# Signalling of finished output tiles from two engines to the store queue in the combine stage

A Trainium2 kernel in raw Bass, reviewed for correctness before it was run.

## The reference

~~~python
import math
import jax, jax.numpy as jnp
from jax import lax
import numpy as np
D_MODEL = 1024
BATCH = 1
SEQ = 512
DEPTH = 1
DEC_BATCH = 1
DEC_SEQ = 32
PAST_LEN = 512
CHUNK = 64
GDN_HEADS = 8
GDN_DK = 128
GDN_DV = 128
GDN_DIM = GDN_HEADS * GDN_DK
GDN_VDIM = GDN_HEADS * GDN_DV
QKV_DIM = 2 * GDN_DIM + GDN_VDIM
CONV_W = 4
LRU_WIDTH = D_MODEL
LRU_BLOCKS = 8
LRU_BW = LRU_WIDTH // LRU_BLOCKS
LRU_C = 8.0
V_END = QKV_DIM
Z_END = V_END + GDN_VDIM
B_END = Z_END + GDN_HEADS
A_END = B_END + GDN_HEADS
LX_END = A_END + LRU_WIDTH
IN_DIM = LX_END + LRU_WIDTH
MIX_DIM = GDN_VDIM + LRU_WIDTH
N_EXPERTS = 64
TOP_K = 8
N_GROUPS = 8
TOPK_GROUPS = 4
EXPERT_FF = 256
SHARED_FF = 256
ROUTED_SCALE = 2.5
MOE_BLOCK = 128
DN_ALPHA = (2.0 * DEPTH) ** 0.25
DN_BETA = (8.0 * DEPTH) ** -0.25
LN_EPS = 1e-5
RMS_EPS = 1e-6
kernel_name = 'hybrid_gdn_rglru_moe_stream_step'
def layer_norm(x, g, b):
    xf = x.astype(jnp.float32)
    mu = jnp.mean(xf, -1, keepdims=True)
    xc = xf - mu
    var = jnp.mean(xc * xc, -1, keepdims=True)
    return (xc * lax.rsqrt(var + LN_EPS) * g + b).astype(x.dtype)
def l2norm(t):
    return t * lax.rsqrt(jnp.sum(t * t, -1, keepdims=True) + 1e-6)
def causal_dwconv(x, buf, w, b=None):
    T = x.shape[1]
    xp = jnp.concatenate([buf.astype(x.dtype), x], axis=1)
    out = xp[:, 0:T] * w[0]
    for j in range(1, CONV_W):
        out = out + xp[:, j:j + T] * w[j]
    if b is not None:
        out = out + b
    return out, xp[:, T:]
def gdn_chunked(q, k, v, beta, g, s0, chunk):
    bsz, T, H, dk = q.shape
    dv = v.shape[-1]
    n = T // chunk
    def blocks(t):
        t = t.reshape((bsz, n, chunk, H) + t.shape[3:])
        return jnp.moveaxis(t, 3, 1)
    q, k, v, beta, g = blocks(q), blocks(k), blocks(v), blocks(beta), blocks(g)
    g = jnp.cumsum(g, axis=-1)
    causal = jnp.tril(jnp.ones((chunk, chunk), bool))
    strict = jnp.tril(jnp.ones((chunk, chunk), bool), -1)
    decay = jnp.exp(jnp.where(causal, g[..., :, None] - g[..., None, :], -jnp.inf))
    k_beta = k * beta[..., None]
    lower = jnp.where(strict, jnp.einsum('bhnid,bhnjd->bhnij', k_beta, k) * decay, 0.0)
    m = lower + jnp.eye(chunk, dtype=lower.dtype)
    rhs = jnp.concatenate([v * beta[..., None], k_beta * jnp.exp(g)[..., None]], -1)
    sol = lax.linalg.triangular_solve(m, rhs, left_side=True, lower=True, unit_diagonal=True)
    u, w = sol[..., :dv], sol[..., dv:]
    qk = jnp.einsum('bhnid,bhnjd->bhnij', q, k) * decay
    g_last = g[..., -1]
    q_dec = q * jnp.exp(g)[..., None]
    k_dec = k * jnp.exp(g_last[..., None] - g)[..., None]
    def step(s, inp):
        u_c, w_c, qk_c, qd_c, kd_c, gl_c = inp
        v_new = u_c - jnp.einsum('bhcd,bhde->bhce', w_c, s)
        o_c = jnp.einsum('bhcd,bhde->bhce', qd_c, s) + jnp.einsum('bhij,bhje->bhie', qk_c, v_new)
        s = s * jnp.exp(gl_c)[..., None, None] + jnp.einsum('bhcd,bhce->bhde', kd_c, v_new)
        return s, o_c
    xs = tuple(jnp.moveaxis(t, 2, 0) for t in (u, w, qk, q_dec, k_dec, g_last))
    s_fin, o = lax.scan(step, s0, xs)
    o = jnp.moveaxis(jnp.moveaxis(o, 0, 2), 1, 3).reshape(bsz, T, H, dv)
    return o, s_fin
def _lin_combine(e1, e2):
    a1, b1 = e1
    a2, b2 = e2
    return a1 * a2, a2 * b1 + b2
def route(x2, router_w, router_bias):
    T = x2.shape[0]
    scores = jax.nn.sigmoid((x2 @ router_w).astype(jnp.float32))
    biased = scores + router_bias.astype(jnp.float32)
    grp = biased.reshape(T, N_GROUPS, N_EXPERTS // N_GROUPS)
    grp_score = lax.top_k(grp, 2)[0].sum(-1)
    _, gidx = lax.top_k(grp_score, TOPK_GROUPS)
    gmask = jax.nn.one_hot(gidx, N_GROUPS).sum(-2) > 0
    emask = jnp.repeat(gmask, N_EXPERTS // N_GROUPS, axis=-1)
    _, idx = lax.top_k(jnp.where(emask, biased, -jnp.inf), TOP_K)
    gw = jnp.take_along_axis(scores, idx, -1)
    gw = gw / jnp.sum(gw, -1, keepdims=True) * ROUTED_SCALE
    return idx, gw
def routed_experts(x2, idx, gw, w_gate, w_up, w_down):
    T, D = x2.shape
    A = T * TOP_K
    n_blocks = (A + N_EXPERTS * (MOE_BLOCK - 1)) // MOE_BLOCK + 1
    flat_e = idx.reshape(A)
    order = jnp.argsort(flat_e)
    e_sorted = flat_e[order]
    counts = jnp.bincount(flat_e, length=N_EXPERTS)
    padded = (counts + MOE_BLOCK - 1) // MOE_BLOCK * MOE_BLOCK
    pad_end = jnp.cumsum(padded)
    pad_start = pad_end - padded
    start = jnp.cumsum(counts) - counts
    dest = pad_start[e_sorted] + jnp.arange(A) - start[e_sorted]
    row_tok = jnp.full((n_blocks * MOE_BLOCK,), T, jnp.int32).at[dest].set((order // TOP_K).astype(jnp.int32))
    row_gate = jnp.zeros((n_blocks * MOE_BLOCK,), jnp.float32).at[dest].set(gw.reshape(A)[order])
    blk_e = jnp.minimum(jnp.searchsorted(pad_end, jnp.arange(n_blocks) * MOE_BLOCK, side='right'), N_EXPERTS - 1)
    x_pad = jnp.concatenate([x2, jnp.zeros((1, D), x2.dtype)], 0)
    def one_block(args):
        rows, gates, e = args
        xb = x_pad[rows]
        h = jax.nn.silu(xb @ w_gate[e]) * (xb @ w_up[e])
        return (h @ w_down[e]) * gates[:, None].astype(xb.dtype)
    ys = lax.map(one_block, (row_tok.reshape(n_blocks, MOE_BLOCK), row_gate.reshape(n_blocks, MOE_BLOCK), blk_e))
    return jax.ops.segment_sum(ys.reshape(-1, D), row_tok, num_segments=T + 1)[:T]
def hybrid_layer(x, gdn_buf, s0, lru_buf, h0, start_pos, gdn_chunk,
                 w_in, gdn_conv_w, gdn_a_log, gdn_dt_bias, gdn_norm_w,
                 lru_conv_w, lru_conv_b, lru_wa, lru_ba, lru_wx, lru_bx, lru_lambda,
                 w_out, ln1_g, ln1_b, router_w, router_bias,
                 exp_w_gate, exp_w_up, exp_w_down, sh_w_gate, sh_w_up, sh_w_down, ln2_g, ln2_b):
    f32 = jnp.float32
    bsz, T, _ = x.shape
    proj = x @ w_in
    qkv_raw, z, b_raw, a_raw, lx, ly = jnp.split(proj, [V_END, Z_END, B_END, A_END, LX_END], axis=-1)
    qkv, gdn_buf_new = causal_dwconv(qkv_raw, gdn_buf, gdn_conv_w)
    qkv = jax.nn.silu(qkv.astype(f32))
    q, k, v = jnp.split(qkv, [GDN_DIM, 2 * GDN_DIM], axis=-1)
    q = l2norm(q.reshape(bsz, T, GDN_HEADS, GDN_DK)) * (GDN_DK ** -0.5)
    k = l2norm(k.reshape(bsz, T, GDN_HEADS, GDN_DK))
    v = v.reshape(bsz, T, GDN_HEADS, GDN_DV)
    beta = jax.nn.sigmoid(b_raw.astype(f32))
    g = -jnp.exp(gdn_a_log.astype(f32)) * jax.nn.softplus(a_raw.astype(f32) + gdn_dt_bias.astype(f32))
    o, s_new = gdn_chunked(q, k, v, beta, g, s0.astype(f32), gdn_chunk)
    o = o * lax.rsqrt(jnp.mean(o * o, -1, keepdims=True) + RMS_EPS) * gdn_norm_w.astype(f32)
    o = o * jax.nn.silu(z.astype(f32).reshape(bsz, T, GDN_HEADS, GDN_DV))
    o = o.reshape(bsz, T, GDN_VDIM)
    xc, lru_buf_new = causal_dwconv(lx, lru_buf, lru_conv_w, lru_conv_b)
    xc = xc.astype(f32)
    xb = xc.reshape(bsz, T, LRU_BLOCKS, LRU_BW)
    r = jax.nn.sigmoid(jnp.einsum('btki,kij->btkj', xb, lru_wa.astype(f32)).reshape(bsz, T, LRU_WIDTH) + lru_ba.astype(f32))
    i = jax.nn.sigmoid(jnp.einsum('btki,kij->btkj', xb, lru_wx.astype(f32)).reshape(bsz, T, LRU_WIDTH) + lru_bx.astype(f32))
    log_a = LRU_C * r * jax.nn.log_sigmoid(lru_lambda.astype(f32))
    a = jnp.exp(log_a)
    mult = jnp.sqrt(-jnp.expm1(2.0 * log_a))
    pos = start_pos + jnp.arange(T)
    mult = jnp.where((pos == 0)[None, :, None], 1.0, mult)
    bt = mult * i * xc
    bt = bt.at[:, 0].add(a[:, 0] * h0.astype(f32))
    _, h = lax.associative_scan(_lin_combine, (a, bt), axis=1)
    h_new = h[:, -1]
    lru_out = h * jax.nn.gelu(ly.astype(f32))
    mix = jnp.concatenate([o, lru_out], -1).astype(x.dtype) @ w_out
    h1 = layer_norm(DN_ALPHA * x + mix, ln1_g, ln1_b)
    x2 = h1.reshape(-1, D_MODEL)
    idx, gw = route(x2, router_w, router_bias)
    shared = (jax.nn.silu(x2 @ sh_w_gate) * (x2 @ sh_w_up)) @ sh_w_down
    ffn = shared + routed_experts(x2, idx, gw, exp_w_gate, exp_w_up, exp_w_down).astype(shared.dtype)
    y = layer_norm(DN_ALPHA * h1 + ffn.reshape(h1.shape), ln2_g, ln2_b)
    dt = x.dtype
    return y, gdn_buf_new.astype(dt), s_new.astype(dt), lru_buf_new.astype(dt), h_new.astype(dt)
def setup_inputs(seed: int = 0) -> dict:
    key = jax.random.key(seed)
    ks = jax.random.split(key, 40)
    f32 = jnp.float32
    L = DEPTH
    def nrm(k, shape, scale):
        return jax.random.normal(k, shape, f32) * scale
    dt = jnp.exp(jax.random.uniform(ks[10], (L, GDN_HEADS), f32, math.log(1e-3), math.log(1e-1)))
    s_lam = jax.random.uniform(ks[15], (L, LRU_WIDTH), f32, 0.9, 0.999) ** (1.0 / LRU_C)
    return {
        'x_prompt': nrm(ks[0], (BATCH, SEQ, D_MODEL), 1.0),
        'x_sample': nrm(ks[1], (DEC_BATCH, DEC_SEQ, D_MODEL), 1.0),
        'state_gdn_conv': nrm(ks[2], (L, DEC_BATCH, CONV_W - 1, QKV_DIM), 1.0),
        'state_gdn': nrm(ks[3], (L, DEC_BATCH, GDN_HEADS, GDN_DK, GDN_DV), 0.5),
        'state_lru_conv': nrm(ks[4], (L, DEC_BATCH, CONV_W - 1, LRU_WIDTH), 1.0),
        'state_lru': nrm(ks[5], (L, DEC_BATCH, LRU_WIDTH), 1.0),
        'w_in': nrm(ks[6], (L, D_MODEL, IN_DIM), D_MODEL ** -0.5),
        'gdn_conv_w': nrm(ks[7], (L, CONV_W, QKV_DIM), CONV_W ** -0.5),
        'gdn_a_log': jnp.log(jax.random.uniform(ks[8], (L, GDN_HEADS), f32, 1.0, 16.0)),
        'gdn_dt_bias': dt + jnp.log(-jnp.expm1(-dt)),
        'gdn_norm_w': 1.0 + nrm(ks[9], (L, GDN_DV), 0.02),
        'lru_conv_w': nrm(ks[11], (L, CONV_W, LRU_WIDTH), CONV_W ** -0.5),
        'lru_conv_b': nrm(ks[12], (L, LRU_WIDTH), 0.02),
        'lru_wa': nrm(ks[13], (L, LRU_BLOCKS, LRU_BW, LRU_BW), LRU_BW ** -0.5),
        'lru_ba': nrm(ks[14], (L, LRU_WIDTH), 0.02),
        'lru_wx': nrm(ks[16], (L, LRU_BLOCKS, LRU_BW, LRU_BW), LRU_BW ** -0.5),
        'lru_bx': nrm(ks[17], (L, LRU_WIDTH), 0.02),
        'lru_lambda': jnp.log(s_lam) - jnp.log1p(-s_lam),
        'w_out': nrm(ks[18], (L, MIX_DIM, D_MODEL), MIX_DIM ** -0.5 * DN_BETA),
        'ln1_g': 1.0 + nrm(ks[19], (L, D_MODEL), 0.02),
        'ln1_b': nrm(ks[20], (L, D_MODEL), 0.02),
        'router_w': nrm(ks[21], (L, D_MODEL, N_EXPERTS), D_MODEL ** -0.5),
        'router_bias': nrm(ks[22], (L, N_EXPERTS), 0.01),
        'exp_w_gate': nrm(ks[23], (L, N_EXPERTS, D_MODEL, EXPERT_FF), D_MODEL ** -0.5),
        'exp_w_up': nrm(ks[24], (L, N_EXPERTS, D_MODEL, EXPERT_FF), D_MODEL ** -0.5),
        'exp_w_down': nrm(ks[25], (L, N_EXPERTS, EXPERT_FF, D_MODEL), EXPERT_FF ** -0.5 * DN_BETA),
        'sh_w_gate': nrm(ks[26], (L, D_MODEL, SHARED_FF), D_MODEL ** -0.5),
        'sh_w_up': nrm(ks[27], (L, D_MODEL, SHARED_FF), D_MODEL ** -0.5),
        'sh_w_down': nrm(ks[28], (L, SHARED_FF, D_MODEL), SHARED_FF ** -0.5 * DN_BETA),
        'ln2_g': 1.0 + nrm(ks[29], (L, D_MODEL), 0.02),
        'ln2_b': nrm(ks[30], (L, D_MODEL), 0.02),
    }
def reference(x_prompt, x_sample, state_gdn_conv, state_gdn, state_lru_conv, state_lru,
              w_in, gdn_conv_w, gdn_a_log, gdn_dt_bias, gdn_norm_w,
              lru_conv_w, lru_conv_b, lru_wa, lru_ba, lru_wx, lru_bx, lru_lambda,
              w_out, ln1_g, ln1_b, router_w, router_bias,
              exp_w_gate, exp_w_up, exp_w_down, sh_w_gate, sh_w_up, sh_w_down, ln2_g, ln2_b):
    yp, ys = x_prompt, x_sample
    bp = x_prompt.shape[0]
    gc_p, gs_p, lc_p, ls_p = [], [], [], []
    gc_s, gs_s, lc_s, ls_s = [], [], [], []
    for l in range(DEPTH):
        lw = (w_in[l], gdn_conv_w[l], gdn_a_log[l], gdn_dt_bias[l], gdn_norm_w[l],
              lru_conv_w[l], lru_conv_b[l], lru_wa[l], lru_ba[l], lru_wx[l], lru_bx[l], lru_lambda[l],
              w_out[l], ln1_g[l], ln1_b[l], router_w[l], router_bias[l],
              exp_w_gate[l], exp_w_up[l], exp_w_down[l], sh_w_gate[l], sh_w_up[l], sh_w_down[l],
              ln2_g[l], ln2_b[l])
        yp, a1, a2, a3, a4 = hybrid_layer(
            yp,
            jnp.zeros((bp, CONV_W - 1, QKV_DIM), yp.dtype),
            jnp.zeros((bp, GDN_HEADS, GDN_DK, GDN_DV), jnp.float32),
            jnp.zeros((bp, CONV_W - 1, LRU_WIDTH), yp.dtype),
            jnp.zeros((bp, LRU_WIDTH), jnp.float32),
            0, CHUNK, *lw)
        gc_p.append(a1); gs_p.append(a2); lc_p.append(a3); ls_p.append(a4)
        ys, b1, b2, b3, b4 = hybrid_layer(
            ys, state_gdn_conv[l], state_gdn[l], state_lru_conv[l], state_lru[l],
            PAST_LEN, ys.shape[1], *lw)
        gc_s.append(b1); gs_s.append(b2); lc_s.append(b3); ls_s.append(b4)
    return (yp, ys,
            jnp.stack(gc_p, 0), jnp.stack(gs_p, 0), jnp.stack(lc_p, 0), jnp.stack(ls_p, 0),
            jnp.stack(gc_s, 0), jnp.stack(gs_s, 0), jnp.stack(lc_s, 0), jnp.stack(ls_s, 0))
_drawn_inputs = setup_inputs
def setup_inputs(seed=0):
    import zlib
    import numpy as np
    out = dict(_drawn_inputs(seed))
    spreads = {}
    factors = {'gdn_norm_w': 2.821, 'lru_ba': 8.0, 'lru_bx': 7.56, 'ln2_g': 2.914, 'ln2_b': 2.769}
    for name, (base, spread) in spreads.items():
        noise = np.random.default_rng([zlib.crc32(name.encode()), seed]).standard_normal(out[name].shape)
        drawn = base * np.exp(spread * noise) if base else spread * noise
        out[name] = __import__('jax').numpy.asarray(drawn.astype(out[name].dtype))
    for name, factor in factors.items():
        out[name] = (out[name] * factor).astype(out[name].dtype)
    return out
~~~

## The kernel before

This version failed with a semaphore race:

~~~text
SemaphoreRace: DVE (I-13650) increments semaphore 120:y_ready from 4 to 5 and is not ordered after SP (I-13379)'s wait for it >= 4, which can be met by Pool (I-13472) (incremented it to 4) and also by this update: on hardware the wait may pass after either.
~~~

Parts that the change does not touch are left out, as marked.

~~~python
import functools
from contextlib import ExitStack
import numpy as np
import concourse.bass as bass
from concourse import mybir
F32 = mybir.dt.float32
BF16 = mybir.dt.bfloat16
I32 = mybir.dt.int32
U32 = mybir.dt.uint32
F32R = mybir.dt.float32r
ALU = mybir.AluOpType
ACT = mybir.ActivationFunctionType
AX = mybir.AxisListType
P = 128
D = 1024
SEQ = 512
DEC = 32
H = 8
DC = D // P
TILES = SEQ // P
QKV = 3 * D
CONV = 4
NQ = QKV // P
NCH = 6 * D // P
LRU_C = 8.0
GAP = CONV - 1
S0 = SEQ + GAP
TW = S0 + DEC + 1
HALF = TW // 2
RW = TW + GAP
NE = 64
TOPK = 8
NG = 8
TOPG = 4
GE = NE // NG
FF = 256
FC = FF // P
T = SEQ + DEC
RANKS = (TILES + 1) * P
EXTRA = T * TOPK // (P + 1) + 1
NO_ROW = 1e9
SCALE = 2.5
ALPHA = 2.0 ** 0.25
LN_EPS = 1e-5
RMS_EPS = 1e-6
BIG = 1e30
LEVELS = 7
CONSTS = {}
# ... lines 49 to 54 left out
N_CONSTS = _at
PARAMS = {}
# ... lines 57 to 61 left out
N_PARAMS = _at
# ... lines 63 to 83 left out
def rsqrt(nc, steps, out, y, scratch, factor=1.0):
    g, h = scratch
    steps.link(nc.vector.tensor_scalar(g.bitcast(I32), y.bitcast(I32), -0.5, 1597463007.0, ALU.mult, ALU.add))
    for step in range(4):
# ... lines 88 to 90 left out
        if step < 3:
            steps.link(nc.vector.tensor_tensor(g, g, h, ALU.mult))
        else:
            steps.link(nc.vector.scalar_tensor_tensor(out, g, factor, h, ALU.mult, ALU.mult))
def inverse_root(nc, steps, out, y, root, h):
# ... lines 96 to 100 left out
class Memory:
    def __init__(self, nc, ctx):
# ... lines 103 to 107 left out
        self.passed = ctx.enter_context(nc.semaphore("waits_passed"))
        self.ids = self.sbuf(ctx, "slot_ids", NE * 4, U32)
        self.cleared = ctx.enter_context(nc.semaphore("table_cleared"))
        self.bank = [ctx.enter_context(nc.psum_tensor(f"bank{i}", [P, 512], F32)) for i in range(8)]
    def sbuf(self, ctx, name, words, dt=F32):
        return ctx.enter_context(self.nc.sbuf_tensor(name, [P, words], dt))
# ... lines 114 to 119 left out
    def shared_weights(self, ctx):
# ... lines 121 to 125 left out
        self.gu_loaded, self.dn_loaded = ([ctx.enter_context(self.nc.semaphore(f"expert_{n}_loaded_{i}"))
# ... lines 127 to 134 left out
def projection_stage(nc, mem, dram):
    with ExitStack() as ctx:
        def sem(name):
            return ctx.enter_context(nc.semaphore(name))
        C, PR = mem.consts, mem.params
# ... lines 140 to 158 left out
        small = ctx.enter_context(nc.sbuf_tensor("small", [P, 640], F32))
# ... lines 160 to 167 left out
        tails = ctx.enter_context(nc.sbuf_tensor("tails", [P, 32, 2 * GAP], F32))
# ... lines 169 to 181 left out
        s_lru, s_lru_out, s_last = sem("channels_scanned"), sem("lru_outputs_ready"), sem("last_rows_ready")
        s_v = sem("vector_steps")
        s_out = sem("outputs_stored")
        s_empty = sem("empty_entries_ready")
# ... lines 186 to 260 left out
        def _(pe):
            for n in range(16):
                project(pe, n, n % 8, n < 2)
                if n == 0:
                    pe.wait_ge(s_wba, 16)
                    for t in range(TILES + 1):
                        at, w = (t * P, P) if t < TILES else (S0, DEC)
                        for k in range(DC):
                            last = nc.tensor.matmul(mem.bank[4][0:w, 16 * t:16 * t + 16], x_t[:, k, at:at + w],
# ... lines 270 to 380 left out
        def convolve(dve, steps, n, m, j, out):
# ... lines 382 to 392 left out
            for k in range(1, CONV):
                last = nc.vector.scalar_tensor_tensor(out if k == CONV - 1 else acc, r[:, k:k + TW],
                                                      param("conv_w", CONV, k), acc, ALU.mult, ALU.add)
                if k < CONV - 1:
                    steps.link(last)
            return last
        LINKS = CONV
        @block.vector
        def _(dve):
            steps = Steps(dve, s_v)
            for r in raw:
                nc.vector.memset(r[:, 0:GAP], 0.0)
# ... lines 405 to 445 left out
            def convolved_tile(steps, u, j):
                if j >= 2 or not isinstance(u, int):
                    dve.wait_ge(s_fin, u * 8 + ((j - 1 if j >= 2 else 0) - 16))
                convolve(dve, steps, u * 8 + j, u * 8 + (j - 8), j, conv[j % 2]).then_inc(s_conv, 1)
            for j in range(8):
# ... lines 451 to 469 left out
            with dve.Fori(3, 5) as u:
                inner = Steps(dve, s_v, u * (8 * LINKS) + (base - 24 * LINKS))
                for j in range(8):
                    convolved_tile(inner, u, j)
# ... lines 474 to 477 left out
def delta_rule_stage(nc, mem, dram, spent):
    with ExitStack() as ctx:
        def sem(name):
            return ctx.enter_context(nc.semaphore(name))
        C, PR = mem.consts, mem.params
# ... lines 483 to 495 left out
        small = ctx.enter_context(nc.sbuf_tensor("factors", [P, 256], F32))
# ... lines 497 to 501 left out
        ident_b = ctx.enter_context(nc.sbuf_tensor("ident_bf16", [P, P], BF16))
        future_b = ctx.enter_context(nc.sbuf_tensor("future_bf16", [P, 4 * P], BF16))
# ... lines 504 to 508 left out
        s_vb, s_kd = sem("v_beta_ready"), sem("k_decayed_ready")
        s_norm, s_rg, s_grow, s_et = sem("factors_ready"), sem("decay_rows_ready"), sem("decay_sums_ready"), sem("decay_ready")
        s_kk, s_kq, s_u, s_at = sem("kk_ready"), sem("kq_ready"), sem("lower_ready"), sem("attention_ready")
        s_pa, s_p, s_px, s_x = sem("join_product"), sem("join_ready"), sem("join_applied"), sem("inverse_ready")
# ... lines 513 to 515 left out
        s_on, s_ot, s_otr = sem("o_normed"), sem("o_transposed"), sem("o_gated")
        s_v = sem("delta_vector_steps")
        s_out = sem("states_stored")
        block = ctx.enter_context(nc.Block())
# ... lines 520 to 536 left out
        def _(pe):
# ... lines 538 to 575 left out
            def join(t, level):
                _, _, w, levels, _ = tiles[t]
                xt = x_inv_t[t % 2]
                for g, hs in groups:
                    if level:
                        pe.wait_ge(s_x, inverse_steps(t, level - 1, g))
                    else:
                        pe.wait_ge(s_u, 2 * t + g + 1)
                        pe.wait_ge(s_et, 2 * t + g + 1)
                    for h in range(4):
                        out, left = in_bank(4 + g, w, w)[:, h, :], lower_t[0:w, 4 * g + h, 0:w]
                        if level:
                            last = nc.tensor.matmul(out, left, x_inv[0:w, 4 * g + h, 0:w], start=True, stop=True)
                        else:
                            last = nc.tensor.transpose(out, left, C("ident")[0:w, 0:w])
                    last.then_inc(s_pa, 1)
                for g, hs in groups:
# ... lines 593 to 595 left out
                    for h in range(4):
# ... lines 597 to 600 left out
                        if level:
                            last = nc.tensor.matmul(out, left, xt[0:w, 4 * g + h, 0:w], start=True, stop=True)
                        else:
                            last = nc.tensor.transpose(out, left, C("ident")[0:w, 0:w])
                    last.then_inc(s_px, 1)
# ... lines 606 to 692 left out
        def _(act):
# ... lines 694 to 702 left out
            def v_and_k(t):
                w = tiles[t][2]
                for g, hs in groups:
# ... lines 706 to 709 left out
                    last.then_inc(s_vb, 1)
                act.wait_ge(s_norm, t + 1)
                for g, hs in groups:
                    act.wait_ge(s_kt, 2 * t + g + 1)
# ... lines 714 to 764 left out
        def _(pool):
            pool.sem_clear(spent)
            def scale_masks(t, *of):
                _, _, w, levels, _ = tiles[t]
                pool.wait_ge(s_norm, t + 1)
                for level in of:
                    if level >= levels:
                        break
                    if mask_steps(t, level) > 2:
                        pool.wait_ge(s_p, inverse_steps(t, level - 2, 1) if level >= 2 else
                                     inverse_steps(t - 1, tiles[t - 1][3] - (2 - level), 1))
                    mask = C("masks")[0:w, P * level:P * level + w]
# ... lines 777 to 808 left out
        def _(dve):
            steps = Steps(dve, s_v)
            def read_sums(t):
                w = tiles[t][2]
                dve.wait_ge(s_ss, t + 1)
                nc.vector.tensor_scalar(norm_a[0:w], mem.bank[6][0:w, 0:2 * H], 1e-6, None, ALU.add).then_inc(s_ssr, 1)
            def factors(t):
# ... lines 816 to 824 left out
                nc.vector.tensor_scalar(ks_f[i][0:w], ks_f[i][0:w], -1.0, None, ALU.mult)
                nc.vector.tensor_tensor(qs_f[i][0:w], rq, eg[0:w, t, :], ALU.mult).then_inc(s_norm, 1)
            def k_state_read(t):
                w = tiles[t][2]
                for g, hs in groups:
                    dve.wait_ge(s_ks, 2 * t + g + 1)
                    dve.wait_ge(s_vb, 2 * t + g + 1)
                    dve.wait_ge(s_norm, t + 1)
                    for h in range(4):
                        n = 4 * g + h
# ... lines 835 to 862 left out
            def join(t, level):
# ... lines 864 to 872 left out
                for g, hs in groups:
# ... lines 874 to 877 left out
                    if 0 < level < levels - 1:
                        nc.vector.tensor_tensor(x_inv[0:w, hs, 0:w], x_inv[0:w, hs, 0:w], in_bank(g, w, w),
                                                ALU.subtract)
                    nc.vector.tensor_tensor(xt[0:w, hs, 0:w], xt[0:w, hs, 0:w] if level else eye,
                                            in_bank(2 + g, w, w), ALU.subtract).then_inc(s_x, 1)
            def output(t, g):
# ... lines 884 to 946 left out
W_GU = DC * 2 * FF
W_EXP = W_GU + FC * D
BY_TENSOR = 4
RAW = 3
ROWS = 3
HALF_GU = W_GU // 2
# ... lines 953 to 982 left out
W_OUT_PARTS = (0, 1, 4, 9, 2 * DC)
def mixing_stage(nc, mem, dram, route):
    with ExitStack() as ctx:
        def sem(name):
            return ctx.enter_context(nc.semaphore(name))
        C, PR = mem.consts, mem.params
# ... lines 989 to 1015 left out
        before_b, ones_b = (ctx.enter_context(nc.sbuf_tensor(n, [P, P], BF16)) for n in ("before_bf16", "ones_bf16"))
# ... lines 1017 to 1024 left out
        s_sel, s_rank, s_placed, s_count = sem("chosen_ready"), sem("ranks_ready"), sem("entries_placed"), sem("experts_counted")
        s_extra, s_extra_row, s_v = sem("extra_blocks"), sem("extra_blocks_rows"), sem("mix_vector_steps")
        s_listed, s_ids = sem("entries_listed"), sem("slot_ids_loaded")
        block = ctx.enter_context(nc.Block())
# ... lines 1029 to 1058 left out
        def _(pe):
            def mix(t, chunks=range(2 * DC)):
# ... lines 1061 to 1065 left out
                for f in chunks:
                    if t == 0 and f in W_OUT_PARTS:
                        pe.wait_ge(s_w[W_OUT_PARTS.index(f)], 16)
                    half = (zt if f < DC else lru)[:, f % DC, at:at + w]
                    for n in range(2):
                        last = nc.tensor.matmul(mem.bank[n][0:w, :], half, w_out[:, f, 512 * n:512 * n + 512],
# ... lines 1072 to 1074 left out
            def ranks(t):
                pe.wait_ge(s_sel, t + 1)
                for other in range(t + 1):
                    last = nc.tensor.matmul(mem.bank[4][:, NE:2 * NE], before_b[:, :] if other == t else ones_b[:, :],
                                            route.chosen[:, other, :], start=(other == 0), stop=(other == t))
                last.then_inc(s_rank, 1)
# ... lines 1081 to 1152 left out
        def _(dve):
            steps = Steps(dve, s_v)
            nc.vector.tensor_copy(before_b[:, :], C("before"))
            nc.vector.tensor_copy(ones_b[:, :], C("ones"))
# ... lines 1157 to 1290 left out
def expert_stage(nc, mem, dram, route):
    with ExitStack() as ctx:
        def sem(name):
            return ctx.enter_context(nc.semaphore(name))
        C = mem.consts
# ... lines 1296 to 1308 left out
        extra_ids = ctx.enter_context(nc.sbuf_tensor("extra_ids", [P, 4], U32))
# ... lines 1310 to 1430 left out
                last.then_inc(s_gu, 1)
            def transpose_hidden(b):
                pe.wait_ge(s_hid, b + 1)
                if b:
                    pe.wait_ge(s_hdr, b)
                for c in range(FC):
                    last = nc.tensor.transpose(mem.bank[6][:, P * c:P * c + P], hidden[:, P * c:P * c + P], C("ident"))
                last.then_inc(s_hdt, 1)
            def down(b):
                pe.wait_ge(s_hdr, b + 1)
                pe.wait_ge(s_dn_w[b % RAW], 16 * (b // RAW + 1))
                for n, (read, done) in enumerate(((s_y0, s_dn0), (s_y1, s_dn1))):
                    if b:
                        pe.wait_ge(read, b)
                    for c in range(FC):
                        last = nc.tensor.matmul(mem.bank[4 + n][:, :], hidden_t[:, c, :],
                                                w_dn[b % RAW][:, c, 512 * n:512 * n + 512],
                                                start=(c == 0), stop=(c == FC - 1))
                    last.then_inc(done, 1)
            transpose_rows(0)
            for b in range(NE):
                up(b)
                transpose_rows(b + 1)
                if b:
                    down(b - 1)
                transpose_hidden(b)
            down(NE - 1)
            def extra(i):
                pe.wait_ge(s_xrows, i * 16 + 16)
                pe.sem_inc(mem.passed, 1)
                for h in range(2):
                    for k in range(4):
                        at = P * (4 * h + k)
                        last = nc.tensor.transpose(mem.bank[h][:, P * k:P * k + P], rows[0][:, at:at + P], C("ident"))
                last.then_inc(s_xrt, 1)
                pe.wait_ge(s_xtr, i + 1)
                pe.sem_inc(mem.passed, 1)
                for k in range(DC):
                    last = nc.tensor.matmul(mem.bank[2][:, :], x_t[:, k, :], w_gu[0][:, 512 * k:512 * k + 512],
                                            start=(k == 0), stop=(k == DC - 1))
                last.then_inc(s_xgu, 1)
                pe.wait_ge(s_xhid, i + 1)
                pe.sem_inc(mem.passed, 1)
                for c in range(FC):
                    last = nc.tensor.transpose(mem.bank[6][:, P * c:P * c + P], hidden[:, P * c:P * c + P], C("ident"))
                last.then_inc(s_xhdt, 1)
                pe.wait_ge(s_xhdr, i + 1)
                pe.sem_inc(mem.passed, 1)
                for n in range(2):
                    for c in range(FC):
                        last = nc.tensor.matmul(mem.bank[4 + n][:, :], hidden_t[:, c, :],
                                                w_dn[0][:, c, 512 * n:512 * n + 512], start=(c == 0), stop=(c == FC - 1))
                last.then_inc(s_xdn, 1)
            extra_blocks(pe, extra)
        @block.scalar
        def _(act):
            def split(b, u):
                if b >= NE:
                    return
                if u == 0:
                    act.wait_ge(s_gu_w[b % RAW], 16 * (b // RAW + 1))
                    if b >= 2:
                        act.wait_ge(s_gu, b - 1)
                nc.scalar.activation(half(w_hi[b % 2], u), half(w_gu[b % RAW], u), ACT.Copy).then_inc(s_whi, 1)
            def read_rows(b):
                if b >= NE:
                    return
                if b >= 2:
                    act.wait_ge(s_gu, b - 1)
                for h in range(2):
                    act.wait_ge(s_xt, 2 * b + h + 1)
                    nc.scalar.activation(x_hi[b % 2][:, 4 * h:4 * h + 4, :], in_fours(mem.bank[h]), ACT.Copy)\
                        .then_inc(s_xhi, 1)
            def write_y(b):
                act.wait_ge(s_dn0, b + 1)
                if b >= 2:
                    act.wait_ge(s_out[b % 2], 16 * (b // 2))
                nc.scalar.activation(y[b % 2][:, 0:512], mem.bank[4][:, :], ACT.Copy, scale=weight[:, b, 2:3])\
                    .then_inc(s_y0, 1)
            for b in range(2):
                for u in range(2):
                    split(b, u)
                if b == 0:
                    read_rows(0)
            for b in range(NE):
                act.wait_ge(s_gu, b + 1)
                if b:
                    act.wait_ge(s_hid, b)
                nc.scalar.activation(act_g, mem.bank[2 + b % 2][:, 0:FF], ACT.Silu).then_inc(s_g, 1)
                read_rows(b + 1)
                split(b + 2, 0)
                if b:
                    write_y(b - 1)
                split(b + 2, 1)
            write_y(NE - 1)
            def extra(i):
                act.wait_ge(s_xrt, i + 1)
                act.sem_inc(mem.passed, 1)
                for h in range(2):
                    last = nc.scalar.activation(x_t[:, 4 * h:4 * h + 4, :], in_fours(mem.bank[h]), ACT.Copy)
                last.then_inc(s_xtr, 1)
                act.wait_ge(s_xgu, i + 1)
                act.sem_inc(mem.passed, 1)
                nc.scalar.activation(act_g, mem.bank[2][:, 0:FF], ACT.Silu).then_inc(s_xg, 1)
                act.wait_ge(s_xdn, i + 1)
                act.sem_inc(mem.passed, 1)
                nc.scalar.activation(y[0][:, 0:512], mem.bank[4][:, :], ACT.Copy, scale=extra_weight).then_inc(s_xy0, 1)
            extra_blocks(act, extra)
        @block.vector
        def _(dve):
            def split(b, u):
                if b >= NE:
                    return
                dve.wait_ge(s_whi, 2 * b + u + 1)
                nc.vector.tensor_tensor(half(w_lo[b % 2], u), half(w_gu[b % RAW], u), half(w_hi[b % 2], u),
                                        ALU.subtract).then_inc(s_wlo, 1)
            def split_rows(b):
                if b >= NE:
                    return
                for h in range(2):
                    dve.wait_ge(s_xhi, 2 * b + h + 1)
                    at = slice(4 * h, 4 * h + 4)
                    nc.vector.tensor_tensor(x_lo[b % 2][:, at, :], in_fours(mem.bank[h]), x_hi[b % 2][:, at, :],
                                            ALU.subtract).then_inc(s_xlo, 1)
            def write_y(b):
                dve.wait_ge(s_dn1, b + 1)
                if b >= 2:
                    dve.wait_ge(s_out[b % 2], 16 * (b // 2))
                nc.vector.tensor_scalar(y[b % 2][:, 512:D], mem.bank[5][:, :], weight[:, b, 2:3], None, ALU.mult)\
                    .then_inc(s_y1, 1)
            for b in range(2):
                for u in range(2):
                    split(b, u)
                if b == 0:
                    split_rows(0)
            for b in range(NE):
                dve.wait_ge(s_g, b + 1)
                if b:
                    dve.wait_ge(s_hdt, b)
                nc.vector.tensor_tensor(hidden, act_g, mem.bank[2 + b % 2][:, FF:2 * FF], ALU.mult).then_inc(s_hid, 1)
                split_rows(b + 1)
                split(b + 2, 0)
                if b:
                    write_y(b - 1)
                dve.wait_ge(s_hdt, b + 1)
                if b:
                    dve.wait_ge(s_dn1, b)
                nc.vector.tensor_copy(hidden_t, mem.bank[6][:, 0:FC * P].rearrange("p (c i) -> p c i", c=FC))\
                    .then_inc(s_hdr, 1)
                split(b + 2, 1)
            write_y(NE - 1)
            def extra(i):
                dve.wait_ge(s_xg, i + 1)
                dve.sem_inc(mem.passed, 1)
                nc.vector.tensor_tensor(hidden, act_g, mem.bank[2][:, FF:2 * FF], ALU.mult).then_inc(s_xhid, 1)
                dve.wait_ge(s_xhdt, i + 1)
                dve.sem_inc(mem.passed, 1)
                nc.vector.tensor_copy(hidden_t, mem.bank[6][:, 0:FC * P].rearrange("p (c i) -> p c i", c=FC))\
                    .then_inc(s_xhdr, 1)
                dve.wait_ge(s_xdn, i + 1)
                dve.sem_inc(mem.passed, 1)
                nc.vector.tensor_scalar(y[0][:, 512:D], mem.bank[5][:, :], extra_weight, None, ALU.mult).then_inc(s_xy1, 1)
            extra_blocks(dve, extra)
def combine_stage(nc, mem, dram, route):
    with ExitStack() as ctx:
        def sem(name):
            return ctx.enter_context(nc.semaphore(name))
        def take(name, *dims):
            return mem.carve(mem.sbuf(ctx, name, int(np.prod(dims))), 0, *dims)
        C = mem.consts
        n_got = 4
        got = [take(f"expert_rows{i}", TOPK, D) for i in range(n_got)]
        acc = [take(f"sum{i}", D) for i in range(TILES + 1)]
        out = [take(f"out{i}", D) for i in range(2)]
        ln = take("norm", 2, D)
        stats = [take(f"stats{i}", 32) for i in range(2)]
        s_ln = sem("norm_loaded")
        s_acc = [sem(f"residual_loaded_{i}") for i in range(TILES + 1)]
        s_got = [[sem(f"expert_rows_{part}_loaded_{i}") for i in range(n_got)] for part in ("first", "others")]
        s_sum, s_all = sem("rows_summed"), sem("token_sums_ready")
        s_norm, s_gain, s_y, s_v = sem("normed"), sem("gained"), sem("y_ready"), sem("combine_vector_steps")
        s_var, s_dev, s_scale = sem("variance_ready"), sem("deviation_ready"), sem("norm_factors_ready")
        s_out = [sem("y_stored_0"), sem("y_stored_1")]
        block = ctx.enter_context(nc.Block())
        tiles = token_tiles()
        order = [tiles[TILES], *tiles[:TILES]]
        by_token = dram["expert_rows"].rearrange("(t j) d -> t j d", j=TOPK)
        parts = (slice(0, BY_TENSOR), slice(BY_TENSOR, TOPK))
        @block.sync
        def _(sp):
            for n, (t, _, w, _, _) in enumerate(order):
                if n >= n_got:
                    sp.wait_ge(s_all, n - n_got + 1)
                sp.dma_start(acc[n][0:w], dram["residual"][P * t:P * t + w, :]).then_inc(s_acc[n], 16)
                for part in (1, 0):
                    js = parts[part]
                    sp.dma_start(got[n % n_got][0:w, js, :], by_token[P * t:P * t + w, js, :])\
                        .then_inc(s_got[part][n % n_got], 16)
                if n == 0:
                    sp.dma_start(ln, dram["norms"][:, 2:4, :]).then_inc(s_ln, 16)
            for n, (t, _, w, _, _) in enumerate(order):
                sp.wait_ge(s_y, n + 1)
                sp.dma_start(dram["y"][P * t:P * t + w, :], out[n % 2][0:w]).then_inc(s_out[n % 2], 16)
            sp.wait_ge(s_out[0], 48)
            sp.wait_ge(s_out[1], 32)
        @block.tensor
        def _(pe):
            for n, (_, _, w, _, _) in enumerate(order):
                pe.wait_ge(s_got[0][n % n_got], 16 * (n // n_got + 1))
                if n >= 4:
                    pe.wait_ge(s_all, n - 3)
                for c in range(2):
                    for j in range(BY_TENSOR):
                        last = nc.tensor.matmul(mem.bank[2 * (n % 4) + c][0:w, :], C("ident")[0:w, 0:w],
                                                got[n % n_got][0:w, j, 512 * c:512 * c + 512],
                                                start=(j == 0), stop=(j == BY_TENSOR - 1))
                    last.then_inc(s_sum, 1)
        @block.scalar
        def _(act):
            for n, (_, _, w, _, _) in enumerate(order):
                st = stats[n % 2][0:w]
                act.wait_ge(s_var, n + 1)
                nc.scalar.activation(st[:, 17:18], st[:, 13:14], ACT.Sqrt, bias=C("ln_eps")[0:w]).then_inc(s_dev, 1)
                if n < TILES:
                    act.wait_ge(s_scale, n + 1)
                    nc.scalar.activation(acc[n][0:w], acc[n][0:w], ACT.Identity, bias=st[:, 18:19],
                                         scale=st[:, 15:16]).then_inc(s_norm, 1)
        @block.gpsimd
        def _(pool):
            pool.wait_ge(s_ln, 16)
            for n, (_, _, w, _, _) in enumerate(order[:TILES]):
                pool.wait_ge(s_norm, n + 1)
                if n >= 2:
                    pool.wait_ge(s_out[n % 2], 16 * (n // 2))
                pool.tensor_tensor(out[n % 2][0:w], acc[n][0:w], ln[0:w, 0, :], ALU.mult).then_inc(s_gain, 1)
                pool.wait_ge(s_gain, n + 1)
                pool.tensor_tensor(out[n % 2][0:w], out[n % 2][0:w], ln[0:w, 1, :], ALU.add).then_inc(s_y, 1)
        @block.vector
        def _(dve):
            steps = Steps(dve, s_v)
            for n, (_, _, w, _, _) in enumerate(order):
                rows = got[n % n_got]
                dve.wait_ge(s_acc[n], 16)
                dve.wait_ge(s_got[1][n % n_got], 16 * (n // n_got + 1))
                a = acc[n][0:w]
                for j in range(BY_TENSOR, TOPK):
                    steps.link(nc.vector.tensor_tensor(a, a, rows[0:w, j, :], ALU.add))
                st = stats[n % 2][0:w]
                if 2 <= n:
                    dve.wait_ge(s_norm, n - 1)
                for c in range(2):
                    dve.wait_ge(s_sum, 2 * n + c + 1)
                    at = slice(512 * c, 512 * c + 512)
                    steps.link(nc.vector.tensor_tensor(a[:, at], a[:, at], mem.bank[2 * (n % 4) + c][0:w, :], ALU.add))
                    last = nc.vector.bn_stats(st[:, 6 * c:6 * c + 6], a[:, at])
                last.then_inc(s_all, 1)
                dve.wait_ge(s_all, n + 1)
                nc.vector.bn_aggr(st[:, 12:14], st[:, 0:12]).then_inc(s_var, 1)
                dve.wait_ge(s_var, n + 1)
                if n == TILES:
                    dve.wait_ge(s_ln, 16)
                    steps.done(nc.vector.scalar_tensor_tensor(a, a, st[:, 12:13], ln[0:w, 0, :],
                                                              ALU.subtract, ALU.mult))
                steps.done(nc.vector.tensor_scalar(st[:, 14:15], st[:, 13:14], LN_EPS, None, ALU.add))
                dve.wait_ge(s_dev, n + 1)
                inverse_root(nc, steps, st[:, 15:16], st[:, 14:15], st[:, 17:18], st[:, 16:17])
                if n < TILES:
                    nc.vector.scalar_tensor_tensor(st[:, 18:19], st[:, 12:13], -1.0, st[:, 15:16], ALU.mult, ALU.mult)\
                        .then_inc(s_scale, 1)
                else:
                    dve.wait_ge(s_out[n % 2], 16 * (n // 2))
                    nc.vector.scalar_tensor_tensor(out[n % 2][0:w], a, st[:, 15:16], ln[0:w, 1, :],
                                                   ALU.mult, ALU.add).then_inc(s_y, 1)
def build(nc, dram):
    with ExitStack() as ctx:
        dram = dict(dram, h1=nc.dram_tensor("h1_rows", (T, D), F32, kind="Internal").ap(),
                    residual=nc.dram_tensor("residual_rows", (T, D), F32, kind="Internal").ap(),
                    slots=nc.dram_tensor("slot_table", (RANKS * NE, 4), U32, kind="Internal").ap(),
                    expert_rows=nc.dram_tensor("expert_rows", (T * TOPK, D), F32, kind="Internal").ap())
        mem = Memory(nc, ctx)
        route = Routing(mem)
        with ExitStack() as front:
            mem.mixed_rows(front)
            with ExitStack() as delta:
                mem.delta_inputs(delta)
                spent = projection_stage(nc, mem, dram)
                delta_rule_stage(nc, mem, dram, spent)
            mem.shared_weights(front)
            mixing_stage(nc, mem, dram, route)
            expert_stage(nc, mem, dram, route)
        combine_stage(nc, mem, dram, route)
def constant_tables():
    c = np.zeros((P, N_CONSTS), np.float32)
    def put(name, value):
        at, n = CONSTS[name]
        c[:, at:at + n] = value
    p, q = np.arange(P)[:, None], np.arange(P)[None, :]
    put("ident", p == q)
    put("tri", p <= q)
    put("before", p < q)
    put("ones", 1.0)
    put("masks", np.concatenate([((p >> l) % 2 == 1) & ((q >> l) == (p >> l) - 1) for l in range(LEVELS)], 1))
    put("future", np.where(q < p, -BIG, 0.0))
    put("experts", np.arange(NE)[None, :])
    t = np.arange(TILES + 1)[None, :]
    put("valid", (p + P * t) < T)
    put("row", p)
    put("ln_eps", LN_EPS)
    put("over", P * t)
    entries = np.zeros((P, TILES + 1, TOPK, 4))
    token = (p + P * t)[:, :, None]
    entries[..., 0] = token
    entries[..., 1] = token * TOPK + np.arange(TOPK)
    put("entries", entries.reshape(P, -1))
    return c
def kernel(**inputs):
    from concourse import bacc
    from concourse.bass_utils import run_bass_kernel_spmd
    x = {k: np.asarray(v) for k, v in inputs.items()}
    def feature_major(a, n):
        return a.reshape(-1, n, P).transpose(2, 1, 0)
    def rows(a):
        return np.broadcast_to(a.reshape(1, -1), (P, a.size))
    both = np.concatenate([x["x_prompt"][0], x["x_sample"][0]])
    x_t = np.zeros((P, DC, TW), np.float32)
    x_t[:, :, :SEQ] = feature_major(both[:SEQ], DC)
    x_t[:, :, S0:S0 + DEC] = feature_major(both[SEQ:], DC)
    w = x["w_in"][0]
    v_end, z_end = QKV, QKV + D
    lx, ly = z_end + 2 * H, z_end + 2 * H + D
    order = np.concatenate([w[:, lx:lx + D], w[:, ly:ly + D], w[:, :v_end], w[:, v_end:z_end]], 1)
    w_in = order.reshape(DC, P, NCH, P).transpose(2, 1, 0, 3)
    w_ba = w[:, z_end:lx].reshape(DC, P, 2 * H).transpose(1, 0, 2)
    conv_w = np.concatenate([x["lru_conv_w"][0], x["gdn_conv_w"][0]], 1)
    conv_b = np.concatenate([x["lru_conv_b"][0], np.zeros(QKV, np.float32)])
    hist = np.concatenate([x["state_lru_conv"][0, 0], x["state_gdn_conv"][0, 0]], 1)
    params = np.concatenate([
        feature_major(conv_w, 32).reshape(P, -1), feature_major(conv_b, 32).reshape(P, -1),
        feature_major(hist, 32).reshape(P, -1), feature_major(x["state_lru"][0, 0], DC).reshape(P, -1),
        feature_major(x["lru_lambda"][0], DC).reshape(P, -1),
        feature_major(x["lru_ba"][0], DC).reshape(P, -1), feature_major(x["lru_bx"][0], DC).reshape(P, -1),
        rows(x["gdn_dt_bias"][0]), rows(x["gdn_a_log"][0]), x["gdn_norm_w"][0].reshape(P, 1),
        rows(x["router_bias"][0]),
    ], 1)
    gates = np.concatenate([x["lru_wa"][0], x["lru_wx"][0]]).transpose(1, 0, 2)
    w_gu = np.stack([x["exp_w_gate"][0], x["exp_w_up"][0]], 2).reshape(NE, DC, P, 2 * FF).transpose(0, 2, 1, 3)
    w_dn = x["exp_w_down"][0].reshape(NE, FC, P, D).transpose(0, 2, 1, 3)
    w_exp = np.concatenate([w_gu.reshape(NE, P, -1), w_dn.reshape(NE, P, -1)], 2)
    s_gu = np.stack([x["sh_w_gate"][0], x["sh_w_up"][0]], 1).reshape(DC, P, 2 * FF).transpose(1, 0, 2)
    s_dn = x["sh_w_down"][0].reshape(FC, P, D).transpose(1, 0, 2)
    w_sh = np.concatenate([s_gu.reshape(P, -1), s_dn.reshape(P, -1)], 1)
    ins = {
        "consts": constant_tables(), "params": params, "x_t": x_t, "x_rows": both, "w_in": w_in, "w_ba": w_ba,
        "gates": gates, "state": x["state_gdn"][0, 0].transpose(1, 0, 2),
        "w_out": x["w_out"][0].reshape(2 * DC, P, D).transpose(1, 0, 2),
        "norms": np.stack([rows(x[n][0]) for n in ("ln1_g", "ln1_b", "ln2_g", "ln2_b")], 1),
        "w_router": x["router_w"][0].reshape(DC, P, NE).transpose(1, 0, 2), "w_sh": w_sh, "w_exp": w_exp,
    }
    ins = {k: np.ascontiguousarray(v) for k, v in ins.items()}
    outs = {
        "y": (T, D), "tails": (P, 32, 2 * GAP), "states": (2, P, H, P), "lru_last": (P, DC, 2),
    }
    nc = bacc.Bacc("TRN2", target_bir_lowering=False, num_devices=1)
    dram = {}
    for name, a in ins.items():
        dram[name] = nc.dram_tensor(f"in_{name}", a.shape, mybir.dt.from_np(a.dtype), kind="ExternalInput").ap()
    for name, shape in outs.items():
        dram[name] = nc.dram_tensor(f"out_{name}", shape, F32, kind="ExternalOutput").ap()
    build(nc, dram)
    got = run_bass_kernel_spmd(nc, [{f"in_{k}": v for k, v in ins.items()}], core_ids=[0]).results[0]
    y, tails, states, last = (got[f"out_{n}"] for n in outs)
    def tail(lo, hi, which):
        a = tails[:, lo:hi, GAP * which:GAP * (which + 1)]
        return a.transpose(2, 1, 0).reshape(1, 1, GAP, (hi - lo) * P)
    def result(which):
        return (tail(DC, 32, which), states[which].transpose(1, 0, 2)[None, None], tail(0, DC, which),
                last[:, :, which].T.reshape(1, 1, D))
    return (y[:SEQ][None], y[SEQ:][None], *result(0), *result(1))
~~~

## The change

The combine stage sums each token's expert rows with its residual, applies the second layer norm and stores `y`, one token tile at a time. Pool finishes the first four tiles in the order, and the vector engine finishes the last one itself to shorten the tail. The change gives the vector engine's tile its own semaphore, `last_y_ready`, so that `y_ready` is raised by Pool alone. The sync queue waits on `y_ready` for the first four stores and on `last_y_ready` for the fifth.

~~~diff
--- before.py
+++ after.py
@@ -1607,9 +1607,10 @@
         s_ln = sem("norm_loaded")
         s_acc = [sem(f"residual_loaded_{i}") for i in range(TILES + 1)]
         s_got = [[sem(f"expert_rows_{part}_loaded_{i}") for i in range(n_got)] for part in ("first", "others")]
         s_sum, s_all = sem("rows_summed"), sem("token_sums_ready")
-        s_norm, s_gain, s_y, s_v = sem("normed"), sem("gained"), sem("y_ready"), sem("combine_vector_steps")
+        s_norm, s_gain, s_y, s_last_y = sem("normed"), sem("gained"), sem("y_ready"), sem("last_y_ready")
+        s_v = sem("combine_vector_steps")
         s_var, s_dev, s_scale = sem("variance_ready"), sem("deviation_ready"), sem("norm_factors_ready")
         s_out = [sem("y_stored_0"), sem("y_stored_1")]
         block = ctx.enter_context(nc.Block())
         tiles = token_tiles()
@@ -1628,9 +1629,12 @@
                         .then_inc(s_got[part][n % n_got], 16)
                 if n == 0:
                     sp.dma_start(ln, dram["norms"][:, 2:4, :]).then_inc(s_ln, 16)
             for n, (t, _, w, _, _) in enumerate(order):
-                sp.wait_ge(s_y, n + 1)
+                if n < TILES:
+                    sp.wait_ge(s_y, n + 1)
+                else:
+                    sp.wait_ge(s_last_y, 1)
                 sp.dma_start(dram["y"][P * t:P * t + w, :], out[n % 2][0:w]).then_inc(s_out[n % 2], 16)
             sp.wait_ge(s_out[0], 48)
             sp.wait_ge(s_out[1], 32)
         @block.tensor
@@ -1699,9 +1703,9 @@
                         .then_inc(s_scale, 1)
                 else:
                     dve.wait_ge(s_out[n % 2], 16 * (n // 2))
                     nc.vector.scalar_tensor_tensor(out[n % 2][0:w], a, st[:, 15:16], ln[0:w, 1, :],
-                                                   ALU.mult, ALU.add).then_inc(s_y, 1)
+                                                   ALU.mult, ALU.add).then_inc(s_last_y, 1)
 def build(nc, dram):
     with ExitStack() as ctx:
         dram = dict(dram, h1=nc.dram_tensor("h1_rows", (T, D), F32, kind="Internal").ap(),
                     residual=nc.dram_tensor("residual_rows", (T, D), F32, kind="Internal").ap(),
~~~

## The check

The check is the build for the chip, then a run in the instruction-level simulator with its race detector on. The run must end, and the outputs must be finite and agree with the reference within bounds. The ways it can end:

A. it passes
B. a data race: two accesses to the same memory (SBUF, PSUM or DRAM) that nothing orders, a PSUM bank conflict among them
C. a semaphore race: a wait that different increments can meet, or an increment or clear that is not ordered with a wait and can change what the wait sees
D. deadlock or hang: instructions wait on each other for ever, whether the build finds the cycle, the simulator stops, or the run times out
E. NaN or inf turns up in an output or on the way
F. wrong values: finite, but they differ from the reference by more than the check allows
G. a read of memory that was never written or still holds another tile's data, or an access out of bounds
H. the build refuses the kernel: no space, an operand or instruction that the hardware rules do not allow, or a check of the builder such as low-precision accumulation
I. the chip stops the program with an error

## The review, before the run

`TILES` is 4, so `order` has five entries: n=0 is the 32-row decode tile and n=1..4 are the full tiles. Pool finishes n=0..3 and DVE finishes n=4.

**The reported race.** Previously both Pool and DVE raised `s_y`. DVE's last instruction is not ordered after Pool's n=3 add, so a wait for 4 could pass with one of Pool's tiles missing. Now only Pool raises `s_y`, from 1 to 4 in program order, against SP waits for 1, 2, 3 and 4. `s_last_y` has one increment and one wait, `sp.wait_ge(s_last_y, 1)`. No wait for `s_y >= 5` remains in the stage.

**`out[0]` and `out[1]`.**
- `out[0]` serves n=0, 2 and 4. Pool at n=2 waits for `s_out[0] >= 16`. DVE at n=4 waits for `16 * (n // 2)` = 32, which means stores 0 and 2 have both landed.
- Store 4 is issued only after `s_last_y`, which rides on the DVE instruction that writes `out[0]`.
- `out[1]` serves n=1 and 3, and Pool at n=3 waits for `s_out[1] >= 16`.

**`s_out` counts.** Stores 0, 2, 4 give 48 and stores 1, 3 give 32, matching the closing waits. The Trainium skill's DMA page warns that two transfers in flight on one semaphore can satisfy a wait early. Here store 2 follows Pool's wait for 16 through `s_y >= 3`. Store 4 follows DVE's wait for 32 through `s_last_y`. Store 3 follows Pool's wait for `s_out[1]` through `s_y >= 4`. No two stores of one slot overlap.

**Loads.**
- `got[0]` is reused only at n=4, after SP's `wait_ge(s_all, 1)`. DVE raises `s_all` after its own row adds and after `s_sum >= 2`, so both readers are finished.
- That chain also puts the n=0 waits on `s_got` before the increments from 16 to 32.
- `acc` has five separate tiles.

**PSUM.** n=4 returns to banks 0 and 1, and PE first waits for `s_all >= n - 3` = 1, which follows DVE's reads of those banks.

**Statistics.** `stats` alternates by parity. DVE waits for `s_norm >= n - 1`, so at n=2 and n=4 ScalarE has consumed n=0 and n=2. At n=4 ScalarE only takes the square root, and DVE waits for `s_dev >= 5`.

**Deadlock.** SP's load loop stalls only at n=4 on the first `s_all`, which needs none of the stores. DVE's n=4 wait needs store 2, which needs Pool n=2, which needs `s_norm >= 3` and store 0. ScalarE's n=2 work needs `s_scale >= 3`, which DVE produces before n=4. No cycle appears.

**Values of the last tile.** DVE forms `(a - mean) * ln[0]`, then multiplies by the inverse deviation and adds `ln[1]`. `ln` holds norms 2 and 3, the gain and bias of the second norm. The earlier tiles use scale `rstd` and bias `-mean * rstd`, then gain and bias on Pool, which is the same formula. The final DVE operands all start at partition 0, are fp32 and lie in SBUF.

**Initialisation and bounds.** The 32-row tile is sliced `0:w` everywhere, and the store rows `P * t` to `P * t + w` end at 544.

**Resources.** One more semaphore is allocated. `y_ready` is number 120, and the stage declares 26 semaphores instead of 25. The name is not repeated in the code shown.

**Least trusted place.** The omitted bodies, especially `inverse_root` and the routing and expert writes that fill `expert_rows`, cannot be checked here. The earlier failure names DVE's final increment. If the detector reports as the run proceeds, little beyond the last store remained unexamined for races, but the output comparison had not been reached. The extra semaphore also shifts the numbers of those declared after it, which would matter if a reused number kept an old value.

Chances: A 0.86, B 0.02, C 0.03, D 0.01, E 0.01, F 0.05, G 0.01, H 0.01, I 0.00.

Forecast: A

## The result

The version passed the check. It also gave the right result on a Trainium2 chip.

## Why

The earlier run settles what was wrong. It named a wait by SP for `y_ready` at 4 that either Pool's or DVE's increment could meet. In `order`, `TILES` is 4, so n=0 to 3 are finished by Pool and n=4 by DVE.

In the old code the last wait before DVE's final instruction was `dve.wait_ge(s_out[n % 2], 16 * (n // 2))`, which at n=4 is `s_out[0] >= 32`. That proves stores 0 and 2 landed, so SP had passed its wait for 3. It says nothing about Pool's n=3 tile, and none of DVE's earlier waits in the stage depends on Pool. If DVE ran first, it would raise `s_y` from 3 to 4, and SP could store `out[1]` before Pool's final add into it. The detector reported the other order of the same pair, from 4 to 5.

**After the change.** Pool alone raises `s_y`, in program order. SP waits for 1, 2, 3 and 4 under `if n < TILES:`, then for `sp.wait_ge(s_last_y, 1)`. DVE raises `s_last_y` once. An early DVE tile now cannot stand in for Pool's. SP executes its waits in order, so store 4 still comes after store 3's wait.

**`out[0]`.** It serves n=0, 2 and 4. Pool waits for 16 before writing n=2, and DVE waits for 32 before writing n=4. Each store follows the signal on the instruction that filled the tile. With a DVE wait of 16 instead of 32, DVE could overwrite the buffer while store 2 reads it (not run).

**`s_out` counts.** `s_out[0]` reaches 16, 32 and 48, and `s_out[1]` 16 and 32; the last value of each is its closing wait. Store 2 is issued only after Pool passed its wait for 16, and store 4 only after DVE passed its wait for 32. No later DMA can fill an earlier wait's count.

**The new count.** Had the branch kept `s_y, n + 1` at n=4, SP would wait for 5 while Pool gives 4, and the kernel would hang (not run). Waiting for `s_last_y` at n + 1 would hang in the same way (not run).

**Reuse at n=4.** SP reloads `got[0]` after `sp.wait_ge(s_all, n - n_got + 1)`, which is 1. DVE raises `s_all` for n=0 after its own row adds and after `s_sum >= 2`, so DVE and PE have both read the rows. PE takes banks 0 and 1 again only after `pe.wait_ge(s_all, n - 3)`, also 1.

**Statistics.** At n=4 DVE reuses `stats[0]` after `s_norm >= 3`, so ScalarE has used the n=2 factors.

The passing run shows that the detector had no further complaint and that the values agree. It does not show how wide the old race's window was, or whether the earlier version ever gave a wrong tile on the chip. The bodies left out, such as `inverse_root`, are covered only by the pass and the chip result.

## On a chip

A simulator pass leaves open how the engines and DMAs interleave under real timing; the chip result shown was right, but it samples the timings of that execution only. The Trainium skill's DMA page says that only a semaphore's full count proves a transfer landed, and the code waits for full multiples of 16 with no two stores of one slot in flight. Whether every chip timing gives the right result rests on the ordering in the code, not on the single result.

## The review in hindsight

The forecast was right. The deciding step was "Now only Pool raises `s_y`, from 1 to 4 in program order, against SP waits for 1, 2, 3 and 4", together with the check that no wait for 5 remained. That closes both the semaphore race and the hang that a half-finished split would leave.

The review also followed the ordering that the split might have disturbed: `out[0]` over its three uses, the `s_out` counts to 48 and 32, and the reuse of `got[0]` and banks 0 and 1 at n=4. Each was closed by a wait with its number.

It could have spelled out why DVE's wait for `s_out[0] >= 32` did not already order the old increment: that wait reaches back to store 2, not to Pool's n=3 tile. The conclusion does not suffer from this. Its doubt about a reused semaphore number holding an old value was hedged, and the run gave no sign of it.

## What to carry to other kernels

When two engines raise one counting semaphore, check whether each increment is ordered after every wait that it could help to meet but that is not meant to count it; a wait on an older buffer's store may reach back one tile too few. Giving each engine its own semaphore removes the ambiguity between the two engines; check that each wait on the moved engine's work takes the new name with a count that engine really gives, and that DMAs in flight on one semaphore do not still mix their counts. After such a split, recount increments against waits for both semaphores and check that buffer reuse is still ordered.
